# A change to a kernel

A Trainium2 kernel in raw Bass. Each change is traced through the code before it is run; then its result is given, and at the end why.

## The inputs

From the reference program:

~~~python
D_MODEL = 1024
BATCH = 1
SEQ = 256
DEPTH = 2
N_META = 16
DEEPNORM_ALPHA = (2 * DEPTH) ** 0.25
DEEPNORM_BETA = (8 * DEPTH) ** -0.25
LN_EPS = 1e-5
RG_WIDTH = 1344
RG_BLOCKS = 8
RG_BLOCK_W = RG_WIDTH // RG_BLOCKS
RG_CONV_W = 4
RG_C = 8.0
GLA_HEADS = 4
GLA_DK = D_MODEL // 2 // GLA_HEADS
GLA_DV = D_MODEL // GLA_HEADS
GLA_QK = GLA_HEADS * GLA_DK
GLA_VD = GLA_HEADS * GLA_DV
GLA_RANK = 16
GLA_TAU = 16.0
GLA_CHUNK = 64
GLA_PAD = (-N_META) % GLA_CHUNK
D_FF = 3584
N_EXPERTS = 8
TOP_K = 2
N_REC = (DEPTH + 1) // 2
N_GLA = DEPTH // 2
DEPTH_2 = 1
CHUNK = 64
Q_BLOCK = 128
EPS = 1e-6
MLA_HEADS = 8
MLA_NOPE = 64
MLA_ROPE = 32
MLA_QK = MLA_NOPE + MLA_ROPE
MLA_V = 64
MLA_Q_LORA = 384
MLA_KV_LORA = 256
ROPE_THETA = 10000.0
DIFF_HEADS = 4
DIFF_HEAD_DIM = 64
DIFF_V = 2 * DIFF_HEAD_DIM
REL_BUCKETS = 32
REL_MAX_DIST = 128
MIX_WIDTH = MLA_HEADS * MLA_V + DIFF_HEADS * DIFF_V
IN_WIDTH = sum(IN_WIDTHS)
IN_SPLITS = np.cumsum(IN_WIDTHS)[:-1].tolist()
N_GROUPS = 4
def setup_inputs(seed=0):
    out = dict(first_inputs(seed))
    for name, value in second_inputs(seed + 1).items():
        if name != "x":
            out[name + "_2"] = value
    return out
def setup_inputs(seed=0):
    import zlib
    import numpy as np
    out = dict(_drawn_inputs(seed))
    spreads = {}
    factors = {'rg_b_gates': 8.0,
     'gla_b_gate': 3.771,
     'gla_norm_g': 8.0,
     'b_ada_2': 2.726,
     'norm1_g_2': 6.603,
     'mla_cq_g_2': 8.0,
     'mla_ckv_g_2': 8.0,
     'mla_q_g_2': 8.0,
     'mla_k_g_2': 8.0,
     'diff_q_g_2': 8.0,
     'diff_k_g_2': 8.0,
     'lambda_q1_2': 8.0,
     'lambda_k1_2': 7.549,
     'lambda_q2_2': 8.0,
     'lambda_k2_2': 5.703,
     'diff_subln_g_2': 4.345,
     'norm2_g_2': 2.77,
     'b_rg_2': 7.099,
     'b_re_2': 8.0}
    for name, (base, spread) in spreads.items():
        noise = np.random.default_rng([zlib.crc32(name.encode()), seed]).standard_normal(out[name].shape)
        drawn = base * np.exp(spread * noise) if base else spread * noise
        out[name] = __import__('jax').numpy.asarray(drawn.astype(out[name].dtype))
    for name, factor in factors.items():
        out[name] = (out[name] * factor).astype(out[name].dtype)
    return out
~~~

## The kernel

This version passes the check below. Parts that the changes do not touch are left out, as marked.

~~~python
from contextlib import ExitStack
import math
import numpy as np
import concourse.bass as bass
from concourse import mybir
F32 = mybir.dt.float32
F32R = mybir.dt.float32r
I32 = mybir.dt.int32
U32 = mybir.dt.uint32
ALU = mybir.AluOpType
ACT = mybir.ActivationFunctionType
AX = mybir.AxisListType
# ... lines 13 to 15 left out
T = 272
CW = 2048
NRAW, NSPL = 4, 3
# ... lines 19 to 27 left out
TILES = [(2, 16, 0), (0, 128, 16), (1, 128, 144)]
XTILES = [(0, 128, 16), (1, 128, 144)]
QTILES = [(0, 128, 0), (1, 128, 128)]
C_ID, C_CM, C_SM, C_AM, C_IF, C_UP, C_IO, C_END = 0, 128, 256, 528, 912, 928, 1056, 1312
# ... lines 32 to 49 left out
    def up(self, *keys, by=1):
        self.n += by
        for key in keys:
            self.value[key] = self.n
        return by
    def label(self, key):
        self.value[key] = self.n
    def at(self, *key):
        return 1 if Sig.counting else self.value[key]
# ... lines 59 to 64 left out
    def take(self, e, *key):
        while self.back[self.turn] is None:
            self.turn = (self.turn + 1) % 8
        i = self.turn
        self.turn = (i + 1) % 8
        for sig, *mark in self.back[i]:
            e.wait_ge(sig.s, sig.at(*mark))
        self.back[i] = None
        assert not Sig.counting or key not in self.of, key
        self.of[key] = i
        return self.ps[i]
    def give(self, key, *backs):
        self.back[self.of[key]] = backs
# ... lines 78 to 89 left out
    def __init__(self, raw, hi, lo, pe, name=""):
        self.raw, self.hi, self.lo, self.pe, self.name = raw, hi, lo, pe, name
        self.chunks, self.split, self.index, self.stop, self.kept = [], [], {}, None, set()
    def add(self, key, rows, n, pieces, split=True, zero=False, keep=False):
# ... lines 94 to 101 left out
        for sig in (*self.raw, *((self.hi, self.lo) if self.hi is not None else ())):
            sig.n = 0
def build(nc, d, out):
    ctx = ExitStack()
    sem = lambda name: ctx.enter_context(nc.semaphore(name))
    sb = lambda name, shape, dt=F32: ctx.enter_context(nc.sbuf_tensor(name, shape, dt))
    pe, act, dve, pool = (Sig(sem(f"s_{n}_done")) for n in ("pe", "act", "dve", "pool"))
    bank = Banks([ctx.enter_context(nc.psum_tensor(f"ps{i}", [128, 512], F32)) for i in range(8)])
    landed = {n: Sig(sem(f"s_{n}_in")) for n in (
        "ident", "x", "vec", "row", "cst", "ln0", "ln1", "ln2", "ln3", "rw1", "rw2", "wgu", "bgr", "ngb", "pos0", "pos1",
        "posr", "relb", "small", "br", "out")}
    M = Stream([Sig(sem(f"s_raw{i}_in")) for i in range(NRAW)], Sig(sem("s_hi")), Sig(sem("s_lo")), pe)
    cst = sb("cst", [128, C_END])
    with ExitStack() as own:
        right = lambda name, shape, dt=F32: own.enter_context(nc.sbuf_tensor(name, shape, dt, side="right"))
        xh = right("xh", [128, 8, T], F32R)
        xl = right("xl", [128, 8, T], F32R)
# ... lines 119 to 123 left out
    right = lambda name, shape, dt=F32: ctx.enter_context(nc.sbuf_tensor(name, shape, dt, side="right"))
# ... lines 125 to 132 left out
    rs = sb("rs", [128, 2, 32])
    rtmp = sb("rtmp", [128, 32])
    rwr = sb("rwr", [128, 8, 32])
    rwh = sb("rwh", [128, 8, 32], F32R)
    rwl = sb("rwl", [128, 8, 32], F32R)
# ... lines 138 to 144 left out
    row1 = sb("row1", [128, 512])
    flags = sb("flags", [128, 2], I32)
    idn = cst[:, C_ID:C_ID + 128]
# ... lines 148 to 154 left out
    def plan_ada(n):
        for _ in range(n):
            j = next(n_ada)
            M.add(("ada", j), 128, CW, by_rows(w_ada, 256 * j, 8, 256), split=False)
# ... lines 159 to 175 left out
    for j in range(14):
        M.add(("ffn", "g", j), 128, CW, by_rows(d["ffn_w_in"][0], 256 * j, 8, 256))
        M.add(("ffn", "u", j), 128, CW, by_rows(d["ffn_w_in"][0], 3584 + 256 * j, 8, 256))
        if j == 0:
            plan_ada(2)
        elif j in FFN_ADA:
            plan_ada(1)
    for j in range(14):
        M.add(("ffn", "d", j), 128, CW, by_blocks(d["ffn_w_out"][0], j, 128), keep=True)
    plan_ada(3)
# ... lines 186 to 195 stand in the diff
            M.add((nm, j), 128, CW, by_rows(w_gl, o + 256 * j, 8, 256))
    for j in range(4):
        plan_ada((3, 1, 0, 0)[j])
        M.add(("go", j), 128, CW, by_blocks(d["gla_w_out"][0], j, 128))
    plan_ada(3)
# ... lines 201 to 260 left out
    main.pe, main.act, main.dve, main.S, main.bank = pe, act, dve, R1, bank
    second = Main()
    second.pe, second.act, second.dve, second.S, second.bank = pe, act, dve, R2, bank
    ROUNDS1, ROUNDS2 = ("m1b", "m1c", "m1d"), ("m2b", "m2c", "m2d")
    again1, again2 = Again("m1", NRING1, plan_first, ROUNDS1), Again("m2", NRING, plan_pairs, ROUNDS2)
    at = [0]
# ... lines 267 to 271 left out
    def ph(name, shape, dt=F32):
        return phase_ctx[0].enter_context(nc.sbuf_tensor(f"{name}_{at[0]}", shape, dt))
# ... lines 274 to 282 left out
    I = ph("I", [112, 12, T])
# ... lines 284 to 290 left out
    ngb = ph("ngb", [128, 1024])
# ... lines 292 to 299 left out
    kot = ph("kot", [128, 3, 512])
    vt = ph("vt", [128, 3, 1024])
    rt = ph("rt", [128, 2, 1024])
# ... lines 303 to 330 left out
# ... lines 331 to 336 stand in the diff
# ... lines 337 to 357 left out
    w2 = dict(hh=ph("hh", [128, 2, 8, 128], F32R), hl=ph("hl", [128, 2, 8, 128], F32R), ah=ph("ah", [128, 2, 4, 128]),
              sg=ph("sg", [128, 2, 512]), sel=ph("sel", [128, 2, 2, 128], F32R), selT=ph("selT", [128, 3, 2, 128], F32R),
# ... lines 360 to 366 stand in the diff
    phase_ctx[0].close()
    def mm3(e, o, lh, ll, rh, rl, start, stop):
        e.matmul(o, lh, rh, start=start, stop=False)
        e.matmul(o, lh, rl, start=False, stop=False)
        return e.matmul(o, ll, rh, start=False, stop=stop)
    def weights(e, S, key):
        i = S.index[key]
        _, rows, n, _, s, _ = S.chunks[i]
# ... lines 375 to 377 left out
        e.wait_ge(S.lo.s, S.lo.at(s))
# ... lines 379 to 381 left out
    def split_hi(e, S, s):
        if s >= (len(S.split) if S.stop is None else S.stop):
            return
        i = S.split[s]
        _, rows, n, _, _, _ = S.chunks[i]
        e.wait_ge(S.raw[i % NRAW].s, S.raw[i % NRAW].at(i))
        if s >= NSPL:
            e.wait_ge(S.pe.s, S.pe.at("used", S.split[s - NSPL]))
        e.activation(whi[0:rows, s % NSPL, 0:n], raw[0:rows, i % NRAW, 0:n], ACT.Copy).then_inc(S.hi.s, S.hi.up((s,)))
    def split_lo(e, S, s):
        if s >= (len(S.split) if S.stop is None else S.stop):
            return
        i = S.split[s]
        _, rows, n, _, _, _ = S.chunks[i]
        e.wait_ge(S.hi.s, S.hi.at(s))
        e.tensor_tensor(wlo[0:rows, s % NSPL, 0:n], raw[0:rows, i % NRAW, 0:n], whi[0:rows, s % NSPL, 0:n].bitcast(F32),
                        ALU.subtract).then_inc(S.lo.s, S.lo.up((s,)))
    def load_chunks(e, S, first, last):
        for i in range(first, last):
            _, rows, n, pieces, s, zero = S.chunks[i]
# ... lines 402 to 420 left out
    def act_turn(e, key, tiles, nk, hi, gain=None, shift=None, tmp=None):
        c0, c1 = min(c for _, _, c in tiles), max(c + n for _, n, c in tiles)
        for k in range(nk):
            p, o = bank(key, k)[:, c0:c1], hi[:, k, c0:c1]
            if shift is not None:
                x = tmp[:, k % 2, 0:c1 - c0]
                if k % 2:
                    e.wait_ge(pe.s, pe.at(key, "T", k))
                    if k >= 2:
                        e.wait_ge(dve.s, dve.at(key, "lo", k - 2))
                    e.activation(x, p, ACT.Identity, bias=shift(k), scale=gain(k)).then_inc(act.s, act.up())
                    e.wait_ge(act.s, act.n)
                else:
                    e.wait_ge(dve.s, dve.at(key, "x", k))
                e.activation(o, x, ACT.Copy).then_inc(act.s, act.up((key, "hi", k)))
                continue
            e.wait_ge(pe.s, pe.at(key, "T", k))
            if gain is not None and gain(k) is not None:
                e.activation(o, p, ACT.Copy, scale=gain(k)).then_inc(act.s, act.up((key, "hi", k)))
            else:
                e.activation(o, p, ACT.Copy).then_inc(act.s, act.up((key, "hi", k)))
    def dve_turn(e, key, tiles, nk, hi, lo, gain=None, shift=None, tmp=None):
        c0, c1 = min(c for _, _, c in tiles), max(c + n for _, n, c in tiles)
        for k in range(nk):
            p, oh, ol = bank(key, k)[:, c0:c1], hi[:, k, c0:c1], lo[:, k, c0:c1]
            x = p
            if shift is not None:
                x = tmp[:, k % 2, 0:c1 - c0]
                if k % 2 == 0:
                    e.wait_ge(pe.s, pe.at(key, "T", k))
                    if k >= 2:
                        e.wait_ge(dve.s, dve.at(key, "lo", k - 2))
                    e.tensor_scalar(x, p, gain(k), shift(k), ALU.mult, ALU.add).then_inc(dve.s, dve.up((key, "x", k)))
            e.wait_ge(act.s, act.at(key, "hi", k))
            if shift is None and gain is not None and gain(k) is not None:
                e.scalar_tensor_tensor(ol, p, gain(k), oh.bitcast(F32), ALU.mult, ALU.subtract).then_inc(dve.s, dve.up((key, "lo", k)))
            else:
                e.tensor_tensor(ol, x, oh.bitcast(F32), ALU.subtract).then_inc(dve.s, dve.up((key, "lo", k)))
# ... lines 459 to 464 left out
        for _ in range(3):
# ... lines 466 to 472 left out
        for key in keys:
# ... lines 474 to 478 left out
    def pe_modulation(e, j0, n):
# ... lines 480 to 501 left out
    def act_modulation(e, j0, n):
        def columns(j):
            e.wait_ge(pe.s, pe.at("adac", j))
            for i in range(2):
                ins = e.activation(modc[:, 2 * j + i:2 * j + i + 1], bank("adac", j)[:, i:i + 1], ACT.Identity,
                                   bias=colA[:, 64 + 2 * j + i:65 + 2 * j + i])
                ins.then_inc(act.s, act.up(("ada_col", j)))
        for j in range(j0, j0 + n):
            e.wait_ge(pe.s, pe.at("ada", j))
            if j >= 2:
                e.wait_ge(pe.s, pe.at("adac", j - 2))
            e.activation(ada_row[j % 2], bank("ada", j)[:, 0:256], ACT.Copy).then_inc(act.s, act.up(("ada_row", j)))
            if j:
                columns(j - 1)
        if j0 + n == 24:
            columns(23)
# ... lines 518 to 524 left out
    rows = lambda t: 16 if t == 2 else 128
    def dve_ln(e, key, tiles, ready, s, n_split, sums=True):
# ... lines 527 to 539 left out
        for t, n, _ in tiles:
# ... lines 541 to 543 left out
        for t, n, _ in tiles:
# ... lines 545 to 550 left out
        for _ in range(n_split):
            split_lo(e, M, s)
            s += 1
        for t, n, _ in tiles:
# ... lines 555 to 558 left out
    def act_ln(e, key):
        e.wait_ge(dve.s, dve.at(key, "stat"))
        e.activation(h[:, 0, :], h[:, 0, :], ACT.Identity, bias=rs[:, 0, 0:1], scale=rs[:, 1, 0:1]).then_inc(act.s, act.up((key, "norm")))
    def pool_ln(e, i, *after):
        sig = landed[f"ln{i}"]
# ... lines 564 to 567 left out
    def dve_ln_finish(e, key, i, tiles):
        e.wait_ge(landed[f"ln{i}"].s, landed[f"ln{i}"].at("all"))
        for t, n, _ in tiles:
            a = h[0:n, t, :]
            e.tensor_tensor(a, a, lng[0:n, :], ALU.mult).then_inc(dve.s, dve.up())
        e.wait_ge(dve.s, dve.n)
        for t, n, _ in tiles:
            a = h[0:n, t, :]
            e.tensor_tensor(a, a, lnb[0:n, :], ALU.add).then_inc(dve.s, dve.up((key, "full")))
# ... lines 577 to 590 left out
    def pool_setup(e):
        sig = landed["vec"]
        for o, n, s in ((0, 4, d["rg_conv_w"][0]), (4, 1, d["rg_conv_b"]), (5, 2, d["rg_b_gates"][0]), (7, 1, d["rg_lambda"])):
            e.dma_start(vec[o:o + n, :], s).then_inc(sig.s, sig.up(("all",), by=16))
        sig = landed["row"]
# ... lines 596 to 615 left out
    def pe_setup(e):
        e.wait_ge(landed["ident"].s, landed["ident"].at("all"))
        e.wait_ge(landed["x"].s, landed["x"].at("all"))
        pe_turn(e, "x0", src_h, TILES, 8)
    def pe_vectors(e):
        e.wait_ge(landed["vec"].s, landed["vec"].at("all"))
# ... lines 622 to 627 left out
        e.wait_ge(landed["row"].s, landed["row"].at("all"))
        e.transpose(p[:, 0:128], rowA, idn)
# ... lines 630 to 638 stand in the diff
        e.activation(sp[:, 0, :], sp[:, 0, :], ACT.Exp, scale=-1.0).then_inc(act.s, act.up(("elam",)))
        e.wait_ge(dve.s, dve.at("col"))
        e.activation(silp[:, :, 0:1], silc.unsqueeze(2), ACT.Silu).then_inc(act.s, act.up(("silc",)))
# ... lines 642 to 650 stand in the diff
        e.tensor_copy(colA[:, :], bank("col")[:, 0:128]).then_inc(dve.s, dve.up())
# ... lines 652 to 690 left out
    def pe_rg(e):
# ... lines 692 to 707 left out
        for j in range(6):
# ... lines 709 to 717 left out
            ins.then_inc(pe.s, pe.up(("ro",), used(M, ("ro", j))))
# ... lines 719 to 724 left out
        e.wait_ge(act.s, act.at("ln0", "norm"))
        e.wait_ge(dve.s, dve.at("ln0", "norm"))
        pe_turn(e, "x1", src_h, TILES, 8)
        pe.label(("end_rg",))
    def act_rg(e):
        s = NSPL
        def behind(m):
# ... lines 732 to 738 stand in the diff
# ... lines 739 to 741 left out
            e.activation(X1[:, m, 3:275], p, ACT.Copy).then_inc(act.s, act.up())
            e.activation(X2[:, m, :], p, ACT.Identity, bias=vT[:, m, 4:5], scale=vT[:, m, 3:4]).then_inc(act.s, act.up(("conv", m)))
# ... lines 744 to 751 stand in the diff
# ... lines 752 to 754 left out
            split_hi(e, M, s)
# ... lines 756 to 773 left out
        def behind_y(m):
            e.wait_ge(dve.s, dve.at("ym", m))
            e.activation(xch[:, m, :], I[:, m, :], ACT.Copy).then_inc(act.s, act.up(("yh", m)))
        for m in range(12):
            if m in (7, 9, 11):
                split_hi(e, M, s)
# ... lines 780 to 783 left out
# ... lines 784 to 800 stand in the diff
    def dve_rg(e):
        s = NSPL
        def behind(m):
# ... lines 804 to 810 stand in the diff
# ... lines 811 to 815 left out
# ... lines 816 to 822 stand in the diff
# ... lines 823 to 856 left out
# ... lines 857 to 863 stand in the diff
    def pool_ffn_before(e):
        pool_ln(e, 0, (pe, "end_rg"), (act, "end_rg"), (dve, "end_rg"))
    def pe_ffn(e):
        e.wait_ge(landed["cst"].s, landed["cst"].at("all"))
        for j in range(14):
            for nm in "gu":
                wh, wl = (w.rearrange("p (k n) -> p k n", k=8) for w in weights(e, M, ("ffn", nm, j)))
                for i in range(2):
                    p = bank.take(e, "f" + nm, 2 * j + i)[:, 0:T]
                    for k in range(8):
                        if j == 0 and nm == "g" and i == 0:
                            e.wait_ge(dve.s, dve.at("x1", "lo", k))
                        ins = mm3(e, p, wh[:, k, 128 * i:128 * i + 128], wl[:, k, 128 * i:128 * i + 128], xh[:, k, :], xl[:, k, :],
# ... lines 877 to 879 left out
            if j in FFN_ADA:
# ... lines 881 to 891 stand in the diff
                                  wh[:, i, 512 * q:512 * q + 512], wl[:, i, 512 * q:512 * q + 512], f == 0, f == 27)
            ins = pe_meta_rows(e, front, ("ffn", "d", j), [(fam[:, f, :], f == 0, f == 27) for f in (2 * j, 2 * j + 1)])
            ins.then_inc(pe.s, pe.up(("fd",), used(M, ("ffn", "d", j))))
        for t, q in acc:
            bank.give(("ln1", t, q), (dve, "ln1", "sum"))
        bank.give(("ln1", 2), (dve, "ln1", "sum"))
        pe_modulation(e, 7, 5)
        e.wait_ge(act.s, act.at("ln1", "norm"))
        e.wait_ge(dve.s, dve.at("ln1", "norm"))
        pe_turn(e, "x2", src_h, TILES, 8)
        pe.label(("end_ffn",))
    def act_ffn(e, s):
        e.wait_ge(pe.s, pe.at("end_rg"))
        e.wait_ge(dve.s, dve.at("end_rg"))
        for j in range(14):
# ... lines 907 to 909 left out
            for f in (2 * j, 2 * j + 1):
                g = fsg[:, f % 4, :]
                e.wait_ge(pe.s, pe.at("fg", f))
                if f >= 4:
                    e.wait_ge(dve.s, dve.at("fa", f - 4))
                e.activation(g, bank("fg", f)[:, 0:T], ACT.Silu).then_inc(act.s, act.up(("fg", f)))
                e.wait_ge(dve.s, dve.at("fu", f))
                e.activation(fah[:, f, :], g, ACT.Copy).then_inc(act.s, act.up(("fa", f)))
            if j in FFN_ADA:
                act_modulation(e, 4 + FFN_ADA.index(j), 1)
        for j in range(12):
# ... lines 921 to 929 stand in the diff
    def dve_ffn(e, s):
        e.wait_ge(pe.s, pe.at("end_rg"))
        e.wait_ge(act.s, act.at("end_rg"))
        for j in range(14):
            for _ in range(2):
                split_lo(e, M, s)
                s += 1
            for f in (2 * j, 2 * j + 1):
# ... lines 938 to 941 left out
                e.wait_ge(act.s, act.at("fa", f))
                e.tensor_tensor(fal[:, f, :], g, fah[:, f, :].bitcast(F32), ALU.subtract).then_inc(dve.s, dve.up())
                e.tensor_copy(fam[:, f, :], g[:, 0:32]).then_inc(dve.s, dve.up(("fa", f)))
            if j == 0:
                dve_ln_finish(e, "ln0", 0, TILES)
                dve.label(("ln0", "full"))
# ... lines 948 to 954 stand in the diff
# ... lines 955 to 957 left out
    def router_load(e, sig, *srcs):
        o = 0
        for s, m in srcs:
            e.dma_start(rwr[:, :, o:o + m], s.rearrange("(k p) n -> p k n", p=128)).then_inc(sig.s, sig.up(("all",), by=16))
            o += m
    def act_router_split(e, sig, n, key):
        e.wait_ge(sig.s, sig.at("all"))
        e.activation(rwh[:, :, 0:n], rwr[:, :, 0:n], ACT.Copy).then_inc(act.s, act.up((key,)))
# ... lines 966 to 977 left out
    def pe_chan(e, key, j, first=None):
        wh, wl = (w.rearrange("p (k n) -> p k n", k=8) for w in weights(e, M, (key, j)))
        for i in range(2):
            m = 2 * j + i
            p = bank.take(e, key, m)[:, 0:T]
            for k in range(8):
                ins = mm3(e, p, wh[:, k, 128 * i:128 * i + 128], wl[:, k, 128 * i:128 * i + 128], xh[:, k, :], xl[:, k, :], k == 0, k == 7)
            ins.then_inc(pe.s, pe.up((key, m), used(M, (key, j))) if i else pe.up((key, m)))
            bank.give((key, m), (dve, key, m))
    def pe_tokm(e, key, j, tiles, n, tx=None):
        wh, wl = (w.rearrange("p (k n) -> p k n", k=8) for w in weights(e, M, (key, j)))
        for t, nt, cc in tiles:
            p = bank.take(e, key, j, t)[0:nt, 0:n]
            for k in range(8):
                if tx is not None and t == tiles[0][0]:
                    e.wait_ge(dve.s, dve.at(tx, "lo", k))
                ins = mm3(e, p, xh[:, k, cc:cc + nt], xl[:, k, cc:cc + nt], wh[:, k, :], wl[:, k, :], k == 0, k == 7)
            ins.then_inc(pe.s, pe.up((key, j, t), used(M, (key, j))))
            bank.give((key, j, t), (act, key, j, t))
    def pe_rows_out(e, key, acc, tiles, tx, between=(None,) * 4):
        for j in range(4):
# ... lines 999 to 1001 left out
            for i in range(2):
                k = 2 * j + i
                e.wait_ge(dve.s, dve.at(tx, "lo", k))
# ... lines 1005 to 1011 left out
    def pe_gla(e):
        wh, wl = (w.rearrange("p (k n) -> p k n", k=8) for w in weights(e, M, ("gz", 0)))
        p = bank.take(e, "gz")[0:16, 0:T]
        for k in range(8):
            e.wait_ge(dve.s, dve.at("x2", "lo", k))
# ... lines 1017 to 1023 stand in the diff
        bank.give(("bg",), (dve, "bgT"))
        e.wait_ge(act.s, act.at("zT"))
        e.wait_ge(landed["wgu"].s, landed["wgu"].at("all"))
        for hh in range(4):
# ... lines 1028 to 1038 stand in the diff
            for hh in range(4):
                ins = e.transpose(p[0:n, 128 * hh:128 * hh + 128], E4[:, hh, cc:cc + n], idn)
            ins.then_inc(pe.s, pe.up(("ko", t)))
            bank.give(("ko", t), (act, "ko", t))
        e.wait_ge(dve.s, dve.at("gq", 3))
        for t, n, cc in XTILES:
            p = bank.take(e, "sc", t)
            for hh in range(4):
# ... lines 1047 to 1053 stand in the diff
        e.wait_ge(act.s, act.at("gv", 3, 1))
        e.wait_ge(act.s, act.at("ko", 1))
# ... lines 1056 to 1065 left out
        for t, n, cc in XTILES:
# ... lines 1067 to 1083 left out
        pe_modulation(e, 21, 3)
        e.wait_ge(act.s, act.at("ln2", "norm"))
        e.wait_ge(dve.s, dve.at("ln2", "norm"))
        pe_turn(e, "x4", src_h, QTILES, 8)
        pe.label(("end_gla",))
# ... lines 1089 to 1102 stand in the diff
        e.activation(fl(E3), fl(bb), ACT.Exp, scale=1.0 / 16).then_inc(act.s, act.up(("E3",)))
        e.wait_ge(dve.s, dve.at("dec2"))
        e.activation(fl(E4), fl(lg), ACT.Exp, scale=1.0 / 16).then_inc(act.s, act.up(("E4",)))
# ... lines 1106 to 1117 stand in the diff
                        s += 1
                    e.wait_ge(pe.s, pe.at(key, j, t))
                    e.activation(dst[0:n, t, 256 * j:256 * j + 256], bank(key, j, t)[0:n, 0:256], f).then_inc(act.s, act.up((key, j, t)))
        act_router_split(e, landed["rw1"], 8, "rw1")
        act_modulation(e, 17, 4)
        for _ in range(2):
# ... lines 1124 to 1130 left out
        for _ in range(2):
            split_hi(e, M, s)
            s += 1
        act_ln(e, "ln2")
        act_turn(e, "x4", QTILES, 8, xh, ln_gain(16), ln_shift(16), ln_tmp)
        act.label(("end_gla",))
        return s
    def dve_gla(e, s):
# ... lines 1139 to 1148 stand in the diff
        for hh in range(4):
# ... lines 1150 to 1156 left out
        for hh in range(4):
            e.tensor_tensor_scan(bb[:, hh, :], cst[:, C_SM:C_SM + T], lg[:, hh, :], 0.0, ALU.mult, ALU.add).then_inc(dve.s, dve.up())
        e.wait_ge(dve.s, dve.n)
        for hh in range(4):
# ... lines 1161 to 1165 left out
        for hh in range(4):
            bx = bb[:, hh, 16:272].rearrange("p (c s) -> p c s", s=64)
            dx = lg[:, hh, 16:272].rearrange("p (c s) -> p c s", s=64)
            e.tensor_tensor(dx, bx[:, :, 63:64].to_broadcast([128, 4, 64]), bx, ALU.subtract).then_inc(dve.s, dve.up())
# ... lines 1170 to 1175 stand in the diff
            for m in (2 * j, 2 * j + 1):
                p = bank("gk", m)[:, 0:T]
                e.wait_ge(pe.s, pe.at("gk", m))
                e.tensor_tensor(E2[:, m, :], p, E2[:, m, :], ALU.mult).then_inc(dve.s, dve.up())
                e.wait_ge(act.s, act.at("E4"))
                e.tensor_tensor(E4[:, m, :], p, E4[:, m, :], ALU.mult).then_inc(dve.s, dve.up(("gk", m)))
        e.wait_ge(dve.s, dve.at("decs"))
        for j in range(2):
            split_lo(e, M, s)
            s += 1
            for m in (2 * j, 2 * j + 1):
                p, f = bank("gq", m)[:, 0:T], 128.0 ** -0.5
# ... lines 1188 to 1193 stand in the diff
            for hh in range(4):
                e.copy_predicated(sc[:, t, 128 * hh:128 * hh + 128], cst[:, C_CM:C_CM + 128].bitcast(U32),
                                  bank("sc", t)[:, 128 * hh:128 * hh + 128]).then_inc(dve.s, dve.up(("sc", t)))
        for j in range(6):
            split_lo(e, M, s)
            s += 1
        dve_router_split(e, 8, "rw1")
        for ch in range(4):
            for pr in range(2):
# ... lines 1203 to 1205 left out
                for hh in (2 * pr, 2 * pr + 1):
                    o, a = Sst[:, ch, 256 * hh:256 * hh + 256], bank("kv", ch, pr)[:, 256 * (hh % 2):256 * (hh % 2) + 256]
                    if ch == 0:
                        e.tensor_copy(o, a).then_inc(dve.s, dve.up(("S", ch, pr)))
# ... lines 1210 to 1215 stand in the diff
                e.bn_stats(st[:, 4 * t + hh, 0, :], bank("o", t, hh // 2)[:, 256 * (hh % 2):256 * (hh % 2) + 256]).then_inc(dve.s, dve.up())
                e.wait_ge(dve.s, dve.n)
                e.bn_aggr(mv8[:, 4 * t + hh, :], st[:, 4 * t + hh, 0:1, :]).then_inc(dve.s, dve.up())
# ... lines 1219 to 1229 stand in the diff
                e.tensor_scalar(on[:, t, 256 * hh:256 * hh + 256], bank("o", t, hh // 2)[:, 256 * (hh % 2):256 * (hh % 2) + 256],
                                mv8[:, k, 0:1], rs[:, 1, k:k + 1], ALU.subtract, ALU.mult).then_inc(dve.s, dve.up(("on", t, hh // 2)))
            e.wait_ge(dve.s, dve.n)
            e.tensor_tensor(on[:, t, :], on[:, t, :], rt[:, t, :], ALU.mult).then_inc(dve.s, dve.up(("og",)))
        for _ in range(2):
            split_lo(e, M, s)
# ... lines 1236 to 1248 left out
        up = cst[:, C_UP:C_UP + 128]
# ... lines 1250 to 1263 left out
        for sig in (C.pe, C.act, C.dve):
# ... lines 1265 to 1267 left out
    def ring_slots(nm, last, more, end):
        split = [i for i in range(last - NRAW, last) if M.chunks[i][4] is not None]
# ... lines 1270 to 1275 left out
        for i, (_, _, _, pieces, _, _) in enumerate(C.S.chunks):
# ... lines 1277 to 1286 left out
        for i, ((key, x, _, _, _, u), _, _, pieces, _, _) in enumerate(C.S.chunks):
# ... lines 1288 to 1312 left out
        key, rank, back, number, many = (srt[:, i, :] for i in range(5))
# ... lines 1314 to 1351 left out
    def pe_first(e, C, key, w, extra=None):
# ... lines 1353 to 1487 left out
    def act_first(e, C, key, w, extra=None):
# ... lines 1489 to 1556 left out
    def dve_first(e, C, key, w, r, extra=None):
# ... lines 1558 to 1579 left out
        def up(x):
            step = 0
            for gi, (o, n) in enumerate(GROUPS):
                for nm in "gu":
                    for j in range(n // 256):
                        step += 1
                        if step == 2 and x:
                            gather_out(x - 1)
                        if extra is not None:
                            extra(e, x, step)
                e.wait_ge(C.pe.s, C.pe.at(key, "u", x, gi))
                for b in range(n // 512):
                    g = w["sgm"][:, b, :]
                    e.wait_ge(C.act.s, C.act.at(key, "silu", x, gi, b))
                    e.tensor_tensor(g, g, bk(key, "u", x, gi, b)[:, :], ALU.mult).then_inc(C.dve.s, C.dve.up((key, "mul", x, gi, b)))
                g = w["sgo"][:, 0:n // 4]
                e.wait_ge(C.act.s, C.act.at(key, "siluo", x, gi))
                e.tensor_tensor(g, g, bk(key, "uo", x, gi)[:, 0:n // 4], ALU.mult).then_inc(C.dve.s, C.dve.up((key, "mulo", x, gi)))
            choose(x + 2)
# ... lines 1599 to 1614 left out
    def first_again(e, engine):
# ... lines 1616 to 1618 left out
        with e.If(e.value_load(flags[0:1, 0:1], min_val=0, max_val=1) != 0):
            if engine == "sp":
                load_first(e, C, False)
            for r, key in enumerate(ROUNDS1):
# ... lines 1623 to 1628 left out
                elif engine == "dve":
                    if r:
                        e.wait_ge(C.dve.s, C.dve.n)
# ... lines 1632 to 1655 stand in the diff
        for t in range(2):
            m8, L = gw[:, t, 40:48], gw[:, t, lo:lo + n]
# ... lines 1658 to 1685 left out
    bcast = lambda nm: d[nm].partition_broadcast(128)
    def pe_route1(e):
        pe_router(e, "m1", 8, "rw1", "x4")
        e.wait_ge(dve.s, dve.at("m1", "one"))
        e.wait_ge(dve.s, dve.at("m1", "masks"))
        pe_moe_ranks(e, main, w1["one"], 8)
        e.wait_ge(dve.s, dve.at("places"))
        e.wait_ge(dve.s, dve.at("m1", "hl"))
# ... lines 1694 to 1699 stand in the diff
    def dve_route1(e):
# ... lines 1701 to 1703 left out
        e.memset(w1["one"][:, :], 1.0).then_inc(dve.s, dve.up(("m1", "one")))
        e.wait_ge(pe.s, pe.at("m1", "logits"))
        e.tensor_copy(gw[:, :, 0:8], logits("m1", 8)).then_inc(dve.s, dve.up(("m1", "logits")))
# ... lines 1707 to 1712 left out
    def pool_route1(e):
# ... lines 1714 to 1716 left out
        for t in range(2):
            sig = landed[f"pos{t}"]
# ... lines 1719 to 1729 left out
        for dst, src in ((i2, pkb), (j2, pi)):
# ... lines 1731 to 1743 left out
        for i, (_, bk) in enumerate(STEPS):
# ... lines 1745 to 1750 left out
        for hh in range(4):
# ... lines 1752 to 1762 left out
    def pe_pairs(e, C, key, w, extra=None):
# ... lines 1764 to 1856 left out
    def act_pairs(e, C, key, w, extra=None):
# ... lines 1858 to 1880 left out
        def up(x):
            for step in range(1, 5):
                if step == 1 and x + 1 < NP:
                    choose_sel(x + 1)
                if step == 2:
                    e.wait_ge(C.pe.s, C.pe.at(key, "g", x))
                    if x >= 2:
                        e.wait_ge(C.pe.s, C.pe.at(key, "turn", x - 2))
                    e.activation(w["sg"][:, x % 2, :], bk(key, "g", x)[:, :], ACT.Silu).then_inc(C.act.s, C.act.up((key, "silu", x)))
                if step in (2, 3) and x + 1 < NP:
                    part(x + 1, step - 2)
                if extra is not None:
                    extra(e, x, step)
# ... lines 1894 to 1912 left out
    def dve_pairs(e, C, key, w, r, extra=None):
# ... lines 1914 to 1924 left out
        def up(x):
            for step in range(1, 5):
                if step == 4:
                    g = w["sg"][:, x % 2, :]
                    e.wait_ge(C.act.s, C.act.at(key, "silu", x))
                    e.wait_ge(C.pe.s, C.pe.at(key, "u", x))
                    e.tensor_tensor(g, g, bk(key, "u", x)[:, :], ALU.mult).then_inc(C.dve.s, C.dve.up((key, "mul", x)))
                if extra is not None:
                    extra(e, x, step)
            choose(x + 2)
# ... lines 1935 to 2002 left out
    def pool_mid(e):
        pool_ln(e, 3, (dve, "dl"), (pool, "bias"))
        sig = landed["small"]
        for o, n, s in ((0, 32, d["mla_q_g_2"][:, 64:96]), (32, 32, d["mla_k_g_2"][:, 64:96]), (64, 64, d["lambda_q1_2"]),
# ... lines 2007 to 2012 stand in the diff
# ... lines 2013 to 2018 left out
        e.activation(hn[:, 0, :], h[:, 0, :], ACT.Copy, scale=rs[:, 1, 0:1]).then_inc(act.s, act.up((key, "hn")))
# ... lines 2020 to 2025 left out
    def act_tokm(e, key, j, tiles, s, dst, f=ACT.Copy):
        for t, n, _ in tiles:
# ... lines 2028 to 2218 left out
        for t, _, cc in QTILES:
# ... lines 2220 to 2385 left out
        for cc in (c1, c2, 2 * math.pi - c1 - c2):
# ... lines 2387 to 2525 left out
    hh2, hl2 = (lambda t: w2["hh"][:, t]), (lambda t: w2["hl"][:, t])
    hn_cols = lambda t: hn[:, t, :].rearrange("p (j k) -> p k j", k=8)
    groups = cst[:, C_IO:C_IO + 4].unsqueeze(2).to_broadcast([128, 4, 4])
# ... lines 2529 to 2537 stand in the diff
        e.wait_ge(dve.s, dve.at("m2", "one"))
        e.wait_ge(dve.s, dve.at("m2", "masks"))
        pe_moe_ranks(e, main, w2["one"], 16)
        e.wait_ge(dve.s, dve.at("m2", "gates"))
        e.wait_ge(dve.s, dve.at("m2", "hl"))
# ... lines 2543 to 2549 stand in the diff
                act.s, act.up(("group",)))
        act_top2(e, "m2")
    def dve_route2(e):
        e.wait_ge(pe.s, pe.at("end_mid"))
        e.wait_ge(act.s, act.at("end_mid"))
# ... lines 2555 to 2561 stand in the diff
            dve.s, dve.up(("m2", "logits")))
# ... lines 2563 to 2583 left out
        dve_top2(e, "m2", 20, 16)
# ... lines 2585 to 2590 stand in the diff
        for t in range(2):
# ... lines 2592 to 2595 left out
    def sp_out(e):
        sig = landed["out"]
        for t in range(2):
            e.wait_ge(dve.s, dve.at("result", t))
            e.dma_start(out[0, 128 * t:128 * t + 128, :], h[:, t, :]).then_inc(sig.s, sig.up(("all",), by=16))
        e.wait_ge(sig.s, sig.at("all"))
# ... lines 2602 to 2625 left out
        M.stop = first_split
# ... lines 2627 to 2634 left out
        M.stop = len(M.split)
# ... lines 2636 to 2641 left out
        M.stop = first_split
# ... lines 2643 to 2650 left out
        M.stop = len(M.split)
# ... lines 2652 to 2673 left out
    for sig in (pe, act, dve, pool, *landed.values()):
        sig.n = 0
# ... lines 2676 to 2722 left out
~~~

## The check

Each version is built for the chip and then run in the instruction-level simulator with its race detector on. The run must end, and the outputs must be finite and agree with the reference within bounds. A version can fail by a data race, a semaphore race, a deadlock, NaN or inf, wrong values, a read of memory that it has not written, or a refusal by the build. The simulator fills memory that was never written with NaN and refuses most reads of bytes that still belong to an earlier tile. The race detector takes semaphore waits and drains, with what follows from them, as order. Queue order serves between TensorE's matmuls and transposes, except in the row-tile case below; on another engine it does not order a compute instruction's write after an earlier compute instruction's read, whatever the distance. It also counts as data races, when nothing orders them, two engines on one PSUM bank and 32-partition quadrant, reads included; two matmuls from different row tiles of one tiling mode into one bank and quadrant; and two Pool instructions in which different Q7 cores both read or both write the same 16 partitions, the cores being counted from each operand's start partition. A wait on an engine's compute instruction covers its earlier compute instructions. Most reads of SBUF or PSUM bytes last written under another tensor's name are refused, padding included.

## Change 1, to the kernel above

~~~diff
--- before.py
+++ after.py
@@ -186,10 +186,12 @@
     M.add(("gz", 0), 128, 128, by_rows(w_gl, 3072, 8, 16))
     plan_ada(1)
     M.add(("gk", 0), 128, CW, by_rows(w_gl, 512, 8, 256))
-    plan_ada(5)
+    plan_ada(1)
     M.add(("gk", 1), 128, CW, by_rows(w_gl, 768, 8, 256))
+    plan_ada(2)
     for j in range(2):
         M.add(("gq", j), 128, CW, by_rows(w_gl, 256 * j, 8, 256))
+        plan_ada(2 - 2 * j)
     plan_ada(1)
     for nm, o in (("gv", 1024), ("gr", 2048)):
         for j in range(4):
@@ -331,6 +333,7 @@
     phase()
     hn = sb("hn", [128, 2, 1024])
     vg = sb("vg", [128, 8, 2])
+    br = sb("br", [128, 20])
     pj = ph("pj", [128, 2, 2208])
     sq = ph("sq", [128, 1536])
     qq = ph("qq", [128, 2, 768])
@@ -360,7 +363,6 @@
               gs=ph("gs", [128, 3]), yh=ph("yh", [128, 1024], F32R), yl=ph("yl", [128, 1024], F32R), y=ph("y", [128, 2, 1024]),
               rk=ph("rk", [128, 2, 16]), one=ph("one", [128, 128]), cnt=ph("cnt", [128, 2]))
     more = ph("more", [128, 2, CW])
-    br = ph("br", [128, 20])
     g2t = lnt[:, 0:1024]
     big = ph("big", [128, 2, 24])
     gm = ph("gm", [128, 2, 16], I32)
@@ -630,9 +632,10 @@
         e.transpose(p[:, 128:146], rowB, cst[0:18, C_ID:C_ID + 18]).then_inc(pe.s, pe.up(("col",)))
         bank.give(("col",), (dve, "col"))
     def act_setup(e):
-        for s in range(NSPL):
+        split_hi(e, M, 0)
+        act_turn(e, "x0", TILES, 8, xh)
+        for s in range(1, NSPL):
             split_hi(e, M, s)
-        act_turn(e, "x0", TILES, 8, xh)
         e.wait_ge(dve.s, dve.at("vT"))
         e.activation(sp[:, 0, :], lam, ACT.Abs).then_inc(act.s, act.up())
         e.wait_ge(act.s, act.n)
@@ -642,9 +645,10 @@
     def dve_setup(e):
         e.memset(rowB, 0.0).then_inc(dve.s, dve.up(("rowB",)))
         e.memset(silp[:, :, :], 0.0).then_inc(dve.s, dve.up())
-        for s in range(NSPL):
+        split_lo(e, M, 0)
+        dve_turn(e, "x0", TILES, 8, xh, xl)
+        for s in range(1, NSPL):
             split_lo(e, M, s)
-        dve_turn(e, "x0", TILES, 8, xh, xl)
         e.wait_ge(pe.s, pe.at("vec"))
         e.tensor_copy(vT[:, :, :], bank("vec")[0:112, 0:96].rearrange("p (c n) -> p c n", n=8)).then_inc(dve.s, dve.up(("vT",)))
         e.wait_ge(pe.s, pe.at("col"))
@@ -732,7 +736,7 @@
             e.wait_ge(dve.s, dve.at("conv", m))
             e.activation(xch[:, m, :], X2[:, m, :], ACT.Copy).then_inc(act.s, act.up(("xc", m)))
         for m in range(12):
-            if m in (1, 3, 5, 7, 10):
+            if m in (1, 3, 5, 7, 10, 11):
                 split_hi(e, M, s)
                 s += 1
             p = bank("xr", m)[0:112, 0:T]
@@ -744,8 +748,6 @@
             if m:
                 behind(m - 1)
         behind(11)
-        split_hi(e, M, s)
-        s += 1
         for j in range(4):
             for m in range(3 * j, 3 * j + 3):
                 for g in range(2):
@@ -784,17 +786,17 @@
             if m:
                 behind_y(m - 1)
         behind_y(11)
-        for j in range(3):
+        for j in range(2):
             split_hi(e, M, s)
             s += 1
         act_modulation(e, 0, 2)
-        for _ in range(2):
+        for _ in range(3):
             split_hi(e, M, s)
             s += 1
         act_modulation(e, 2, 2)
+        act_ln(e, "ln0")
         split_hi(e, M, s)
         s += 1
-        act_ln(e, "ln0")
         act_turn(e, "x1", TILES, 8, xh, ln_gain(0), ln_shift(0), ln_tmp)
         act.label(("end_rg",))
         return s
@@ -804,7 +806,7 @@
             e.wait_ge(act.s, act.at("xc", m))
             e.tensor_tensor(xcl[:, m, :], X2[:, m, :], xch[:, m, :].bitcast(F32), ALU.subtract).then_inc(dve.s, dve.up(("xc", m)))
         for m in range(12):
-            if m in (1, 3, 5, 7, 10):
+            if m in (1, 3, 5, 7, 10, 11):
                 split_lo(e, M, s)
                 s += 1
             e.wait_ge(act.s, act.at("conv", m))
@@ -816,7 +818,7 @@
             if m:
                 behind(m - 1)
         behind(11)
-        for _ in range(5):
+        for _ in range(4):
             split_lo(e, M, s)
             s += 1
         def scan(j):
@@ -857,7 +859,9 @@
         for j in range(5):
             split_lo(e, M, s)
             s += 1
-        s = dve_ln(e, "ln0", TILES, ("ro",), s, 1)
+        dve_ln(e, "ln0", TILES, ("ro",), s, 0)
+        split_lo(e, M, s)
+        s += 1
         dve_turn(e, "x1", TILES, 8, xh, xl, ln_gain(0), ln_shift(0), ln_tmp)
         dve.label(("end_rg",))
         return s
@@ -881,11 +885,11 @@
                 pe_modulation(e, 4 + FFN_ADA.index(j), 1)
         acc = {(t, q): bank.take(e, "ln1", t, q) for t, _, _ in XTILES for q in range(2)}
         front = bank.take(e, "ln1", 2)
-        e.wait_ge(dve.s, dve.at("fa", 27))
         for j in range(14):
             wh, wl = (w.rearrange("p (i n) -> p i n", i=2) for w in weights(e, M, ("ffn", "d", j)))
             for i in range(2):
                 f = 2 * j + i
+                e.wait_ge(dve.s, dve.at("fa", f))
                 for t, n, cc in XTILES:
                     for q in range(2):
                         mm3(e, acc[t, q][0:n, :], fah[:, f, cc:cc + n], fal[:, f, cc:cc + n],
@@ -921,9 +925,9 @@
             split_hi(e, M, s)
             s += 1
         act_modulation(e, 7, 5)
+        act_ln(e, "ln1")
         split_hi(e, M, s)
         s += 1
-        act_ln(e, "ln1")
         act_turn(e, "x2", TILES, 8, xh, ln_gain(8), ln_shift(8), ln_tmp)
         act.label(("end_ffn",))
         return s
@@ -948,7 +952,9 @@
         for j in range(12):
             split_lo(e, M, s)
             s += 1
-        s = dve_ln(e, "ln1", TILES, ("fd",), s, 1)
+        dve_ln(e, "ln1", TILES, ("fd",), s, 0)
+        split_lo(e, M, s)
+        s += 1
         dve_turn(e, "x2", TILES, 8, xh, xl, ln_gain(8), ln_shift(8), ln_tmp)
         dve.label(("end_ffn",))
         return s
@@ -1017,7 +1023,6 @@
             ins = mm3(e, p, wh[:, k, :], wl[:, k, :], xh[:, k, :], xl[:, k, :], k == 0, k == 7)
         ins.then_inc(pe.s, pe.up(("gz",), used(M, ("gz", 0))))
         bank.give(("gz",), (act, "zT"))
-        pe_modulation(e, 12, 4)
         p = bank.take(e, "bg")
         e.wait_ge(landed["bgr"].s, landed["bgr"].at("all"))
         e.transpose(p[:, 0:4], bgr[:, :], cst[0:4, C_ID:C_ID + 4]).then_inc(pe.s, pe.up(("bg",)))
@@ -1028,11 +1033,15 @@
             p = bank.take(e, "lg", hh)
             e.matmul(p[:, 0:T], wgu[:, 128 * hh:128 * hh + 128], zT[:, :], start=True, stop=True).then_inc(pe.s, pe.up(("lg", hh)))
             bank.give(("lg", hh), (dve, "lg", hh))
+        pe_chan(e, "gk", 0)
+        pe_modulation(e, 12, 2)
+        pe_chan(e, "gk", 1)
+        pe_chan(e, "gq", 0)
+        pe_modulation(e, 14, 2)
+        pe_chan(e, "gq", 1)
+        pe_modulation(e, 16, 1)
         for j in range(2):
-            pe_chan(e, "gk", j)
-        for j in range(2):
-            pe_chan(e, "gq", j)
-        pe_modulation(e, 16, 1)
+            pe_tokm(e, "gv", j, TILES, 256)
         e.wait_ge(dve.s, dve.at("gk", 3))
         for t, n, cc in TILES:
             p = bank.take(e, "ko", t)
@@ -1047,7 +1056,7 @@
                 ins = e.matmul(p[:, 128 * hh:128 * hh + 128], E2[:, hh, cc:cc + 128], E1[:, hh, cc:cc + 128], start=True, stop=True)
             ins.then_inc(pe.s, pe.up(("sc", t)))
             bank.give(("sc", t), (dve, "sc", t))
-        for j in range(4):
+        for j in range(2, 4):
             pe_tokm(e, "gv", j, TILES, 256)
         for j in range(4):
             pe_tokm(e, "gr", j, XTILES, 256)
@@ -1089,14 +1098,15 @@
     def act_gla(e, s):
         e.wait_ge(pe.s, pe.at("gz"))
         e.activation(zT[:, :], bank("gz")[0:16, 0:T], ACT.Copy).then_inc(act.s, act.up(("zT",)))
-        act_modulation(e, 12, 4)
-        for _ in range(2):
-            split_hi(e, M, s)
-            s += 1
+        split_hi(e, M, s)
+        s += 1
         e.wait_ge(dve.s, dve.at("E1"))
         e.activation(fl(E1), fl(E1), ACT.Exp).then_inc(act.s, act.up())
         e.wait_ge(act.s, act.n)
         e.activation(fl(E1), fl(E1), ACT.Ln, bias=1.0).then_inc(act.s, act.up(("ln1p",)))
+        act_modulation(e, 12, 2)
+        split_hi(e, M, s)
+        s += 1
         e.wait_ge(dve.s, dve.at("dec"))
         e.activation(fl(E1), fl(lg), ACT.Exp, scale=1.0 / 16).then_inc(act.s, act.up(("E1",)))
         e.activation(fl(E2), fl(lg), ACT.Exp, scale=-1.0 / 16).then_inc(act.s, act.up(("E2",)))
@@ -1106,12 +1116,14 @@
         for j in range(4):
             split_hi(e, M, s)
             s += 1
+            if j == 0:
+                act_modulation(e, 14, 2)
         act_modulation(e, 16, 1)
-        for t, n, cc in TILES:
-            e.wait_ge(pe.s, pe.at("ko", t))
-            e.activation(kot[0:n, t, :], bank("ko", t)[0:n, :], ACT.Copy).then_inc(act.s, act.up(("ko", t)))
         for key, tiles, dst, f in (("gv", TILES, vt, ACT.Copy), ("gr", XTILES, rt, ACT.Silu)):
             for j in range(4):
+                for t, n, cc in TILES if (key, j) == ("gv", 2) else ():
+                    e.wait_ge(pe.s, pe.at("ko", t))
+                    e.activation(kot[0:n, t, :], bank("ko", t)[0:n, :], ACT.Copy).then_inc(act.s, act.up(("ko", t)))
                 for t, n, _ in tiles:
                     if t == tiles[-1][0] and (key, j) not in (("gr", 2), ("gr", 3)):
                         split_hi(e, M, s)
@@ -1139,10 +1151,8 @@
         e.wait_ge(pe.s, pe.at("end_ffn"))
         e.wait_ge(act.s, act.at("end_ffn"))
         e.memset(sc[:, :, :], 0.0).then_inc(dve.s, dve.up(("zero",)))
-        dve_ln_finish(e, "ln1", 1, XTILES)
-        for _ in range(2):
-            split_lo(e, M, s)
-            s += 1
+        split_lo(e, M, s)
+        s += 1
         e.wait_ge(pe.s, pe.at("bg"))
         e.tensor_copy(bgT[:, :], bank("bg")[:, 0:4]).then_inc(dve.s, dve.up(("bgT",)))
         e.wait_ge(dve.s, dve.n)
@@ -1170,6 +1180,8 @@
             e.tensor_tensor(lg[:, hh, 0:16], bb[:, hh, 15:16].to_broadcast([128, 16]), bb[:, hh, 0:16], ALU.subtract).then_inc(
                 dve.s, dve.up(("dec2",)))
         e.tensor_copy(decs, E3[:, :, 16:272].rearrange("p h (c s) -> p h c s", s=64)[:, :, :, 63]).then_inc(dve.s, dve.up(("decs",)))
+        split_lo(e, M, s)
+        s += 1
         for j in range(2):
             split_lo(e, M, s)
             s += 1
@@ -1188,6 +1200,7 @@
                 e.wait_ge(pe.s, pe.at("gq", m))
                 e.scalar_tensor_tensor(E1[:, m, :], p, f, E1[:, m, :], ALU.mult, ALU.mult).then_inc(dve.s, dve.up())
                 e.scalar_tensor_tensor(E3[:, m, :], p, f, E3[:, m, :], ALU.mult, ALU.mult).then_inc(dve.s, dve.up(("gq", m)))
+        dve_ln_finish(e, "ln1", 1, XTILES)
         e.wait_ge(dve.s, dve.at("zero"))
         for t, n, cc in XTILES:
             e.wait_ge(pe.s, pe.at("sc", t))
@@ -1210,6 +1223,10 @@
                     else:
                         e.scalar_tensor_tensor(o, Sst[:, ch - 1, 256 * hh:256 * hh + 256], decs[:, hh, ch - 1:ch], a,
                                                ALU.mult, ALU.add).then_inc(dve.s, dve.up(("S", ch, pr)))
+        e.wait_ge(act.s, act.at("gr", 3, 1))
+        e.wait_ge(landed["ngb"].s, landed["ngb"].at("all"))
+        for t in range(2):
+            e.tensor_tensor(rt[:, t, :], rt[:, t, :], ngb[:, :], ALU.mult).then_inc(dve.s, dve.up())
         for t in range(2):
             for hh in range(4):
                 e.wait_ge(pe.s, pe.at("o", t, hh | 1))
@@ -1219,11 +1236,6 @@
         e.wait_ge(dve.s, dve.n)
         e.tensor_scalar(rs[:, 0, 0:8], mv8[:, :, 1], LN_EPS, None, ALU.add).then_inc(dve.s, dve.up())
         dve_rsqrt(e, rs[:, 1, 0:8], rs[:, 0, 0:8], rtmp[:, 0:8])
-        e.wait_ge(act.s, act.at("gr", 3, 1))
-        e.wait_ge(landed["ngb"].s, landed["ngb"].at("all"))
-        for t in range(2):
-            e.tensor_tensor(rt[:, t, :], rt[:, t, :], ngb[:, :], ALU.mult).then_inc(dve.s, dve.up())
-        e.wait_ge(dve.s, dve.n)
         for t in range(2):
             for hh in range(4):
                 k = 4 * t + hh
@@ -1632,24 +1644,30 @@
                     dve_first(e, C, key, w1, r + 1)
                     C.dve.label(("end",))
             wait_every(e, C, "end")
-    def act_moe_parts(e, key, hh, src):
-        for t in range(2):
+    def act_moe_parts(e, key, hh, src, ts=(0, 1)):
+        for t in ts:
             e.activation(hh(t), src(t), ACT.Copy).then_inc(act.s, act.up((key, "hh", t)))
-    def dve_moe_parts(e, key, hh, hl, src):
-        for t in range(2):
+    def dve_moe_parts(e, key, hh, hl, src, ts=(0, 1)):
+        for t in ts:
             e.wait_ge(act.s, act.at(key, "hh", t))
             e.tensor_tensor(hl(t), src(t), hh(t).bitcast(F32), ALU.subtract).then_inc(dve.s, dve.up((key, "hl")))
     def pe_router(e, key, n, split, tx):
+        p = bank.take(e, key, "rows")
+        e.wait_ge(dve.s, dve.at(split))
+        for k in range(8):
+            e.wait_ge(dve.s, dve.at(tx, "lo", k))
+            ins = mm3(e, p[0:n, 0:256], rwh[:, k, 0:n], rwl[:, k, 0:n], xh[:, k, 0:256], xl[:, k, 0:256], k == 0, k == 7)
+        ins.then_inc(pe.s, pe.up((key, "rows")))
+        bank.give((key, "rows"), (act, key, "rows"))
         p = bank.take(e, key, "logits")
-        e.wait_ge(dve.s, dve.at(split))
-        for t, _, cc in QTILES:
-            for k in range(8):
-                if t == 0:
-                    e.wait_ge(dve.s, dve.at(tx, "lo", k))
-                ins = mm3(e, p[:, 32 * t:32 * t + n], xh[:, k, cc:cc + 128], xl[:, k, cc:cc + 128], rwh[:, k, 0:n], rwl[:, k, 0:n],
-                          k == 0, k == 7)
+        e.wait_ge(act.s, act.at(key, "rows"))
+        for t in range(2):
+            ins = e.transpose(p[:, 32 * t:32 * t + n], row1[0:n, 128 * t:128 * t + 128], idn[0:n, 0:n])
         ins.then_inc(pe.s, pe.up((key, "logits")))
         bank.give((key, "logits"), (dve, key, "logits"))
+    def act_router(e, key, n):
+        e.wait_ge(pe.s, pe.at(key, "rows"))
+        e.activation(row1[0:n, 0:256], bank(key, "rows")[0:n, 0:256], ACT.Copy).then_inc(act.s, act.up((key, "rows")))
     logits = lambda key, n: bank(key, "logits")[:, 0:64].rearrange("p (t n) -> p t n", t=2)[:, :, 0:n]
     tw = gw[:, :, 48:64]
     def dve_top2(e, key, lo, n):
@@ -1694,6 +1712,7 @@
     def act_route1(e):
         e.wait_ge(pe.s, pe.at("end_gla"))
         e.wait_ge(dve.s, dve.at("end_gla"))
+        act_router(e, "m1", 8)
         act_top2(e, "m1")
         e.wait_ge(dve.s, dve.at("ln2", "full"))
         act_moe_parts(e, "m1", lambda t: w1["hh"][:, t, :], lambda t: h[:, t, :])
@@ -2007,6 +2026,9 @@
                         (128, 64, d["lambda_k1_2"]), (192, 64, d["lambda_q2_2"]), (256, 64, d["lambda_k2_2"])):
             e.dma_start(gbr2[:, o:o + n], s.partition_broadcast(128)).then_inc(sig.s, sig.up(("all",), by=16))
         router_load(e, landed["rw2"], (d["w_rg_2"][0], 4), (d["w_re_2"][0], 16))
+        sig = landed["br"]
+        e.dma_start(br[:, 0:4], bcast("b_rg_2")).then_inc(sig.s, sig.up(by=16))
+        e.dma_start(br[:, 4:20], bcast("b_re_2")).then_inc(sig.s, sig.up(("all",), by=16))
         e.wait_ge(pe.s, pe.at("values", 3))
         pool_diagonals(e, "g2", modc[:, 40:48])
     def act_mean_sq(e, key):
@@ -2529,9 +2551,6 @@
     def pool_route2(e):
         for s in (pe, act, dve):
             e.wait_ge(s.s, s.at("end_mid"))
-        sig = landed["br"]
-        e.dma_start(br[:, 0:4], bcast("b_rg_2")).then_inc(sig.s, sig.up(by=16))
-        e.dma_start(br[:, 4:20], bcast("b_re_2")).then_inc(sig.s, sig.up(("all",), by=16))
         pool.label(("round_m2",))
     def pe_route2(e):
         pe_router(e, "m2", 20, "rw2", "x7")
@@ -2543,7 +2562,9 @@
     def act_route2(e):
         e.wait_ge(pe.s, pe.at("end_mid"))
         e.wait_ge(dve.s, dve.at("end_mid"))
-        act_moe_parts(e, "m2", hh2, hn_cols)
+        act_moe_parts(e, "m2", hh2, hn_cols, (0,))
+        act_router(e, "m2", 20)
+        act_moe_parts(e, "m2", hh2, hn_cols, (1,))
         e.wait_ge(dve.s, dve.at("group"))
         for t in range(2):
             e.activation(tw[:, t, 10:14], gw[:, t, 0:4], ACT.Exp, bias=tw[:, t, 9:10], accum_out=tw[:, t, 14:15]).then_inc(
@@ -2555,7 +2576,7 @@
         e.wait_ge(dve.s, dve.n)
         e.memset(big[:, :, :], -3.0e38).then_inc(dve.s, dve.up())
         e.memset(w2["one"][:, :], 1.0).then_inc(dve.s, dve.up(("m2", "one")))
-        dve_moe_parts(e, "m2", hh2, hl2, hn_cols)
+        dve_moe_parts(e, "m2", hh2, hl2, hn_cols, (0,))
         e.wait_ge(pe.s, pe.at("m2", "logits"))
         e.wait_ge(landed["br"].s, landed["br"].at("all"))
         e.tensor_tensor(gw[:, :, 0:20], logits("m2", 20), br[:, :].unsqueeze(1).to_broadcast([128, 2, 20]), ALU.add).then_inc(
@@ -2585,6 +2606,7 @@
         e.wait_ge(dve.s, dve.n)
         e.tensor_tensor(tw[:, :, 4:5], tw[:, :, 4:5], tw[:, :, 15:16], ALU.mult).then_inc(dve.s, dve.up())
         dve_top2_gates(e, "m2", 16)
+        dve_moe_parts(e, "m2", hh2, hl2, hn_cols, (1,))
         dve_moe_ranks(e, w2, 16, flags[:, 1:2], CAP)
         e.wait_ge(dve.s, dve.n)
     def dve_out(e):
~~~

### Trace

1. The diff, hunk by hunk.
- Plan: ada chunks are redistributed around gk and gq.
- `br` moves from `ph` to `sb`; its two DMAs move from `pool_route2` to `pool_mid`.
- Setup: splits 1 and 2 move after the x0 turn.
- RG: one split moves into the xr loop at m=11. On Act, modulation (0,2) comes one split earlier and `act_ln` moves before the last split. On DVE the last split leaves `dve_ln`.
- FFN: the wait on `("fa",27)` becomes one wait per f; `act_ln` and the DVE split change as in RG.
- GLA: gk, gq, modulation, gv 0-1 and ko are interleaved differently, `dve_ln_finish` comes later, and the `rt` product comes earlier without its following wait.
- Router: it now produces rows [n,256], copies them to `row1`, and transposes them. The hh/hl parts of m2 are divided by t.

2. Plan counts. The old piece is 1+5+1 and the new is 1+1+2+2+0+1, both 7. The later chunks are 3+1+3 = 7, ending at ada 23. So ada 16 stands before gv and the piece covers 10..16. The new order is gz, 10, gk0, 11, gk1, 12, 13, gq0, 14, 15, gq1, 16, gv0. PE takes 7..11 in FFN, then gz, gk0, 12, 13, gk1, gq0, 14, 15, gq1, 16, gv0. With NRAW=4, could a load wait on a later consumer? 13 follows gk0's slot, gq0 follows 11, 14 follows gk1, 15 follows 12, gq1 follows 13, 16 follows gq0, gv0 follows 14, gv1 follows 15, and gv2 follows gq1. Every predecessor is consumed before the newcomer is needed. gk1's split comes before mod 12, so its slot clears.

3. GLA split numbering. FFN ends with gz and gk0 split. Act then does gk1; after ln1p and mod 12-13, gq0; then gq1, mod 14-15, gv0, gv1, gv2. DVE does gk1; after `decs`, gq0; then gq1 and gv0 in the gk loop, and gv1 and gv2 in the gq loop. Both reach the same s, and the six later ones start at gv3. Ring condition `S.split[s - NSPL]`: gq0 needs gz used, gq1 needs gk0, gv0 needs gk1, gv1 needs gq0, gv2 needs gq1. All are earlier on PE.

4. Does PE taking gv 0-1 before `sc` lock with DVE, which waits for `sc` before its six splits? Its weights are gv0 and gv1, whose lo parts DVE makes in the gk and gq loops, before the `sc` wait. No cycle there.

5. Banks, relative to gz at 0: bg 1, lg 2-5, gk0-1 at 6-7. If each modulation j takes ada j and adac j-1, as the Act side suggests, then 12/13 use 0-3, which need zT, bgT and lg 0-1, all read before ln1p. gk2-3 use 4-5. gq0-1 use 6-7 and need DVE gk 0-1, which need split lo gq1 and Act hi gq1. Act issues hi gq1 before mod 14. Ada 14-15 use 0-3, freed by Act. gq2-3 use 4-5 and need DVE gk 2-3, which follow lo gv0; Act issues hi gv0 after mod 14-15, which PE issues before gq1. Ada 16 needs DVE gq 0-1, after lo gv1. The gv tiles need Act, and finally DVE gq 2-3. The ko tiles use 6, 7, 0, where 0 waits for Act's read of gv 0; Act reads gv 0-1 before ko. The sc and gv2 banks wait on gv 0 and gv 1. The chain advances.

6. Act's ko copy now sits before gv 2. PE waits `act.at("ko", 1)` and `("gv",3,1)`; tile 1 is last in TILES, so every kot tile is covered. For its data PE's ko needs only gk 3, already done.

7. Removed wait after the `rt` product. Are the products visible to `on * rt`? The next loop issues `e.wait_ge(dve.s, dve.n)` after each `bn_stats`, and that value includes both products. The gr wait precedes them, and PE computes gr before kv and o. This closes. The later `dve_ln_finish` keeps its landing wait and its label, ahead of DVE's own later use of h; PE's h transposes ended under `end_ffn`.

8. FFN down. For f=0, PE waits `("fa",0)`; for f=13, 13; for f=27, 27. The label is set on the `fam` copy, after the `fal` subtract, so one wait covers fah, fal and fam. `pe_meta_rows` reads f=2j and 2j+1, both waited on. Taking acc still waits on each bank's back entry.

9. LN hunks. Act now waits for `stat` before the last split_hi, and DVE issues stat without needing that split. DVE's split_lo follows its normalisations and waits for hi. No cycle; the discarded return is replaced by `s += 1`.

10. RG splits. At m=11, s=8 needs xr5 used, which PE marks with xr 11; Act would wait for that result anyway. Its bank depends on older conv readers. DVE's 6+4 equals 5+5, and Act moves one. At the end Act goes from 3,2,1 to 2,3,1, still six. By the counts the third is ro5. Could PE require ro5 before ada 0-1? The place of PE modulation and the RG plan are in left-out lines. The printed Act interleaving of modulations with splits suggests that PE interleaves them too. Nothing printed shows a cycle, so this remains a residual risk.

11. Setup. Split 0 precedes the turn and splits 1 and 2 follow on both engines. PE's x0 transposes need only landed x and ident. The first ring entries have no PE wait. Closed.

12. `br`: 80 bytes per partition, written in full (0:4, 4:20) by two DMAs totalling 32, and DVE waits for `at("all")`, the second value. The DMAs come after `pool_ln(e, 3, (dve,"dl"), (pool,"bias"))`, inside the mid phase, where `gbr2` is also filled. As `sb` declared after `phase()` beside hn and vg, it survives into phase m2. The old bytes' users precede mid work. The mid-phase tensors, those of `w2` and `more` only shift.

13. Router. Stationary rwh is [128,n], moving xh is 256 columns, and the output is [n,256] fp32 at 1 KiB, within one bank. Act copies rows 0..n-1 to `row1`; PE waits for `("rows")`, then transposes [n,128] with idn[0:n,0:n] to columns 0 and 32. `logits` reads exactly those. All of xh and xl is awaited through k=7. If row1 also served ada rows, Act waits for PE end_gla or end_mid before writing. The fp32 transpose path is exact enough.

14. m2 parts. DVE does t=0, waits for logits, and does t=1 after the gates. Act does hh 0, the router, then hh 1, with no wait on DVE between. PE waits for `("m2","hl")`, now the later value, after issuing ranks; `pe_moe_ranks` is called before that wait, so DVE ranks can advance. m1 places the router copy before `act_top2`, so logits arrive.

15. Weighing. The riskiest new access in sight is PE reading gv 0-1 weights ahead of `sc`, closed by `e.wait_ge(S.lo.s, S.lo.at(s))` with those splits ahead of DVE's `sc` wait. The RG modulation order is partly unseen and would be a deadlock if wrong. The forecast is that the version passes.

Verdict before the run: it passes the check (chance of passing: 79 in 100).

### Result

The version failed with a data race.

~~~text
RaceCondition: Single-core race (core 0)
READ(rs) without proper synchronization with prior op WRITE(rs) which is DVE instruction #509, but this READ is only synchronized with DVE instructions through #508.
Prior Instruction I-34490 : DVE TensorScalarPtr wait:S[s_dve_done]>=430 out=[dt.float32@rs_set+32:[[64, 128], [1, 8]]] in=[dt.float32@rtmp_set:[[32, 128], [1, 8]], 1.5, dt.float32@rs_set+32:[[64, 128], [1, 8]]] op0=AluOpType.add reverse0=False op1=AluOpType.mult reverse1=False apply_transpose=False is_tensor_scalar_addr=False is_scalar_tensor_tensor=True is_tensor_tensor_scan=False negate_second_output=False  update:S[s_dve_done]++1
Current Instruction I-34491 : DVE TensorScalarPtr out=[dt.float32@vt_2_set:[[3072, 128], [1, 256]]] in=[dt.float32@ps4_set:[[512, 128], [1, 256]], dt.float32@mv8_2_set:[[16, 128], [1, 1]], dt.float32@rs_set+32:[[64, 128], [1, 1]]] op0=AluOpType.subtract reverse0=False op1=AluOpType.mult reverse1=False apply_transpose=False is_tensor_scalar_addr=False is_scalar_tensor_tensor=False is_tensor_tensor_scan=False negate_second_output=False  update:S[s_dve_done]++1
~~~

## Trying a fix

The message names a same-engine read after write. The prior DVE instruction, #509, writes eight `rs` values at offset 32 from `rtmp`: that is the output `rs[:, 1, 0:8]` of `dve_rsqrt`. The current one subtracts `mv8` from PSUM and multiplies by `rs` at offset 32, the first `on` product, with k = 0. It carries no wait and is synchronized only through #508. The change moved the `rt` products above the `bn_stats` loop and dropped the `e.wait_ge(dve.s, dve.n)` that followed them. That wait stood between `dve_rsqrt` and the `on` loop, so it also covered `rs`. Step 7 checked it for `rt` alone. A repair must wait for the last reciprocal-root instruction before the first `on` product. Directly after the call is the place, and the products stay early. No other printed wait of this kind was removed.

~~~diff
--- before.py
+++ after.py
@@ -1237,4 +1237,5 @@
         e.tensor_scalar(rs[:, 0, 0:8], mv8[:, :, 1], LN_EPS, None, ALU.add).then_inc(dve.s, dve.up())
         dve_rsqrt(e, rs[:, 1, 0:8], rs[:, 0, 0:8], rtmp[:, 0:8])
+        e.wait_ge(dve.s, dve.n)
         for t in range(2):
             for hh in range(4):
~~~

At that point `dve.n` counts the final write of `rs[:, 1, 0:8]`, so all eight `on` products are ordered after it. The value is reached by DVE's own earlier instructions, so the wait cannot deadlock, and it changes no count and takes no space. The remaining risk is a second fault behind the first: the later `row1` router path, the divided m2 parts or the moved `br` loads, some of which rest on left-out lines. Chance of passing: 84 in 100.

The patched version passed the check.

The pass confirms that the one wait closes the reported race and that the check finds no second fault behind it; the patched version was not run on a chip. The patch cures the fault: the first `on` product now starts after the last write of `rs`. It gives up no part of the change, since the `rt` products stay early. No other printed place needs mending. The other hunks passed together, and none was tested alone.

## Why change 1 failed

The rule is that a DVE instruction which reads what an earlier DVE instruction wrote needs a wait that covers that write, or a drain, between them; queue order is not enough. The check states it by taking, off TensorE, only waits and drains, with what follows from them, as order. Before the change, the wait that ended the `rt` block gave this order to `rs` as well.

The Trainium skill's VectorE page says the DRAIN does not make a same-engine read-after-write safe. It reports that a `tensor_reduce` statistic read as the next op's per-partition scalar came back stale in every trial. This is the same hazard with another writer, so a chip would likely be harmed, with stale reciprocal deviations scaling at least the first `on` product.

The trace in hindsight. Step 7 went wrong. It asked of the removed wait only "Are the products visible to `on * rt`?" and closed that correctly with the waits inside the `bn_stats` loop. It took the wait to serve only the block that it ended, and did not ask what else lay before it in the old order. The body of `dve_rsqrt` is not printed; that it ended in a wait of its own would have had to be assumed, and the old code placed one outside.

Step 10 left a possible deadlock over the RG modulation order as a residual risk. The patched version has that order unchanged and passed, so there is no such fault.

To carry over. When a block that ends in a wait on the engine's own count is moved, or that wait is dropped, list every earlier write which the wait covered, including those before the block, and check that each later reader still has a wait or drain that covers the write, above all for [P,1] scalar operands on VectorE.
